# A change to a kernel

A Trainium2 kernel in Tile for eight cores. Each change is traced through the code before it is run; then its result is given, and at the end why.

## The inputs

From the reference program:

~~~python
D_MODEL = 1024
BATCH = 1
SEQ = 1024
DEPTH = 2
CTX_LEN = 256
GRID_W = 64
NA_HEADS = 4
NA_HEAD_DIM = 64
NA_WIN_ROWS = 8
NA_WIN_COLS = 16
NA_QBLOCK_COLS = 16
NA_KBLOCK_COLS = 32
MLA_HEADS = 4
MLA_NOPE_DIM = 64
MLA_ROPE_DIM = 32
MLA_V_DIM = 64
MLA_Q_RANK = 256
MLA_KV_RANK = 128
MLA_QBLOCK = 128
CM_GROUPS = 4
CM_GROUP_DIM = 64
CM_CHUNK = 128
SC_WIDTH = 256
SC_TAPS = 3
NA_WIDTH = NA_HEADS * NA_HEAD_DIM
MLA_WIDTH = MLA_HEADS * MLA_V_DIM
CM_WIDTH = CM_GROUPS * CM_GROUP_DIM
D_MIX = NA_WIDTH + MLA_WIDTH + CM_WIDTH + SC_WIDTH
IN_SIZES = (NA_WIDTH, NA_WIDTH, NA_WIDTH, NA_WIDTH,
            MLA_Q_RANK, MLA_KV_RANK, MLA_ROPE_DIM, MLA_WIDTH,
            CM_WIDTH, CM_WIDTH, CM_WIDTH,
            SC_WIDTH, SC_WIDTH, SC_WIDTH, SC_WIDTH)
D_IN = sum(IN_SIZES)
IN_SPLIT_POINTS = tuple(int(s) for s in np.cumsum(IN_SIZES)[:-1])
ROPE_BASE = 10000.0
NORM_EPS = 1e-6
NEG_INF = -1e9
kernel_name = "hybrid_headgroup_diffusion_block"
def setup_float32(seed: int = 0) -> dict:
    key = jax.random.key(0)
    ks = jax.random.split(key, 24)
    f32 = jnp.float32
    def nrm(k, shape, scale):
        return jax.random.normal(k, shape, f32) * scale
    return {
        "x": nrm(ks[0], (BATCH, SEQ, D_MODEL), 1.0),
        "c": nrm(ks[1], (BATCH, D_MODEL), 1.0),
        "ctx": nrm(ks[2], (BATCH, CTX_LEN, D_MODEL), 1.0),
        "c_ctx": nrm(ks[3], (D_MODEL,), 1.0),
        "norm_g": 1.0 + nrm(ks[4], (DEPTH, D_MODEL), 0.02),
        "w_mod": nrm(ks[5], (DEPTH, D_MODEL, 3 * D_MODEL), 0.5 * D_MODEL ** -0.5),
        "b_mod": nrm(ks[6], (DEPTH, 3 * D_MODEL), 0.01),
        "w_in": nrm(ks[7], (DEPTH, D_MODEL, D_IN), D_MODEL ** -0.5),
        "na_rpb": nrm(ks[8], (DEPTH, NA_HEADS, 2 * NA_WIN_ROWS - 1, 2 * NA_WIN_COLS - 1), 0.1),
        "mla_qn_g": 1.0 + nrm(ks[9], (DEPTH, MLA_Q_RANK), 0.02),
        "mla_w_uq": nrm(ks[10], (DEPTH, MLA_Q_RANK, MLA_HEADS * (MLA_NOPE_DIM + MLA_ROPE_DIM)), MLA_Q_RANK ** -0.5),
        "mla_kvn_g": 1.0 + nrm(ks[11], (DEPTH, MLA_KV_RANK), 0.02),
        "mla_w_ukv": nrm(ks[12], (DEPTH, MLA_KV_RANK, MLA_HEADS * (MLA_NOPE_DIM + MLA_V_DIM)), MLA_KV_RANK ** -0.5),
        "cm_ln_g": 1.0 + nrm(ks[13], (DEPTH, CM_WIDTH), 0.02),
        "cm_w_s": nrm(ks[14], (DEPTH, CM_GROUPS, CM_CHUNK, CM_CHUNK), CM_CHUNK ** -0.5),
        "cm_b_s": 1.0 + nrm(ks[15], (DEPTH, CM_GROUPS, CM_CHUNK), 0.02),
        "sc_w": nrm(ks[16], (DEPTH, SC_TAPS, SC_WIDTH), SC_TAPS ** -0.5),
        "w_out": nrm(ks[17], (DEPTH, D_MIX, D_MODEL), D_MIX ** -0.5),
        "final_g": 1.0 + nrm(ks[18], (D_MODEL,), 0.02),
    }
def setup_float32(seed=0):
    import zlib
    import numpy as np
    out = dict(_drawn_inputs(seed))
    spreads = {}
    factors = {'ctx': 4.721,
     'norm_g': 6.786,
     'b_mod': 5.656,
     'na_rpb': 64.0,
     'mla_qn_g': 45.49,
     'mla_w_uq': 4.696,
     'mla_kvn_g': 49.529,
     'cm_ln_g': 64.0,
     'cm_b_s': 64.0,
     'final_g': 8.28}
    for name, (base, spread) in spreads.items():
        noise = np.random.default_rng([zlib.crc32(name.encode()), seed]).standard_normal(out[name].shape)
        drawn = base * np.exp(spread * noise) if base else spread * noise
        out[name] = jnp.asarray(drawn.astype(out[name].dtype))
    for name, factor in factors.items():
        out[name] = (out[name] * factor).astype(out[name].dtype)
    return out
def setup_inputs():
    return {k: jnp.asarray(v).astype(jnp.bfloat16) for k, v in setup_float32(0).items()}
~~~

## The kernel

This version passes the check below. Parts that the changes do not touch are left out, as marked.

~~~python
import numpy as np
import ml_dtypes
import concourse.bass as bass
from concourse import mybir
from concourse.expressions import smin, smax
from concourse.kernels.custom_comms.mesh import tile_mesh_allgather_device
BF = mybir.dt.bfloat16
F16 = mybir.dt.float16
F32 = mybir.dt.float32
AF = mybir.ActivationFunctionType
ALU = mybir.AluOpType
AX = mybir.AxisListType
ALL = ("core_a", "core_b", "hbm")
GROUPS = [list(range(8))]
EPS = 1e-6
MLA_SCALE = 96 ** -0.5
C_AQ, C_AK, C_AV, C_AG, C_CQ, C_KV, C_BG, C_CU, C_CV, C_CG, C_DB, C_DC, C_DH, C_DG = (
    0, 256, 512, 768, 1024, 1280, 1440, 1696, 1952, 2208, 2464, 2720, 2976, 3232)
W_GROUPS = [("kv", 256, 768), ("lat", 1024, 1440), ("cv", 1952, 2208), ("dch", 2720, 3232),
            ("aq", 0, 256), ("ag", 768, 1024), ("bgcu", 1440, 1952), ("cgdb", 2208, 2720), ("dg", 3232, 3488)]
GK_F = 640
O_MV, O_MC, GV_F = 0, 260, 324
O_V, O_VC, O_HZ, O_GV, GB_F = 0, 260, 324, 340, 404
def input_shard_spec():
    return {
        "x": (None, ALL, None),
        "ctx": (None, ALL, None),
        "w_mod": (None, None, ALL),
    }
def _tables():
# ... lines 31 to 38 left out
    for i in range(8):
        a = np.tile(ang[128 * i:128 * i + 128].T, (4, 1))
# ... lines 41 to 56 left out
def kernel(tc, ins, outs):
    import contextlib
    ET = mybir.EngineType
    with contextlib.ExitStack() as es:
        es.enter_context(tc.manual_schedule(engines={ET.PE, ET.Activation, ET.DVE, ET.SP}))
        _kernel(tc, ins, outs, es)
def _kernel(tc, ins, outs, es):
    nc = tc.nc
    V, S, P, T, D = nc.vector, nc.scalar, nc.gpsimd, nc.tensor, nc.sync
# ... lines 66 to 78 left out
    dp = es.enter_context(tc.tile_pool(name="dram", bufs=1, space=bass.MemoryType.DRAM))
# ... lines 80 to 82 left out
    def bank(name=None, dt=F32, shape=(128, 512)):
        if name is None:
            rot[0] += 1
            name = ("pj", "T", "X", "T")[rot[0] % 4]
        return pp.tile(list(shape), dt, name=name, bufs=nbuf[name])
    def after(a, b, sync=True):
        cl = mybir.DependencyClass.Sync if sync else mybir.DependencyClass.NoSync
        tc.add_manual_dep(a.ins, b.ins.name, mybir.DependencyInfo(cl, mybir.DependencyReason.DATA), reason="order")
        return a
    def gather(dst, src_, name):
        tile_mesh_allgather_device(tc, dst, src_, "R p f -> S p R f", replica_groups=GROUPS, stream=name)
    vc = cp.tile([16, 128], BF, name="vc")
    vs = cp.tile([64, 128], BF, name="vs")
    vs2 = cp.tile([30, 128], BF, name="vs2")
    xcin = cp.tile([128, 2, 1024], BF, name="xcin")
    x_t = xcin[:, 0, :]
    c_t = xcin[0:32, 1, :]
    idj = cp.tile([128, 256], BF, name="idj_t")
    idh = cp.tile([128, 128], F16, name="idh_t")
    S.dma_start(out=x_t, in_=ins["x"][0, :, :])
    S.dma_start(out=idj[:], in_=idj_d[:, :])
    S.dma_start(out=c_t, in_=ins["ctx"][0, :, :])
# ... lines 105 to 108 left out
    wm = [cp.tile([128, 8, 384], BF, name="wm")]
    wm_load = D.dma_start(out=wm[0][:], in_=ins["w_mod"][0, :, :].rearrange("(k p) c -> p k c", p=128))
    uq, ukv, ws, bsb, bias = [], [], [], [], []
    def load_mla(l, dep=None):
        a = cp.tile([128, 2, 384], BF, name=f"uq{l}")
        d = D.dma_start(out=a[:], in_=ins["mla_w_uq"][l, :, :].rearrange("(k p) c -> p k c", p=128))
        uq.append(a)
        if dep is not None:
            after(d, dep)
        a = cp.tile([128, 512], BF, name=f"ukv{l}")
        D.dma_start(out=a[:], in_=ins["mla_w_ukv"][l, :, :])
        ukv.append(a)
    def load_ws(l):
        a = cp.tile([128, 4, 128], BF, name=f"ws{l}")
        D.dma_start(out=a[:], in_=ins["cm_w_s"][l, :, :, :].rearrange("g i j -> i g j"))
        ws.append(a)
    S.dma_start(out=vs[0:16, :], in_=ins["norm_g"][:, :].rearrange("l (k p) -> (l k) p", p=128))
    S.dma_start(out=vs[16:64, :], in_=ins["b_mod"][:, :].rearrange("l (k p) -> (l k) p", p=128))
# ... lines 127 to 131 left out
    zrow = cp.tile([88, 64], BF, name="zrow")
    V.memset(zrow[:], 0.0)
    t2s = []
    for l in range(2):
        t2 = dp.tile([4, 22, 64], BF, name=f"t2_{l}")
        t2s.append(t2)
    cs = cp.tile([128, 2, 160], F32, name="cs")
    W = [{}, {}]
    WO = [None, None]
    recent = [wm_load]
    def chain(d):
        if len(recent) >= 2:
            after(d, recent[-2])
        recent.append(d)
    def load_w(l, names, dep=None):
        for nm in names:
            for nm_, a, b in W_GROUPS:
                if nm == nm_:
                    t = cp.tile([128, 8, b - a], BF, name=f"w_{nm}")
                    W[l][nm] = (t, a)
                    d = D.dma_start(out=t[:], in_=ins["w_in"][l, :, a:b].rearrange("(k p) c -> p k c", p=128))
                    chain(d)
                    if dep is not None:
                        after(d, dep)
    def wcol(l, nm, col, n):
        t, a = W[l][nm]
        return lambda k: t[:, k, col - a: col - a + n]
    def load_wo(l):
        WO[l] = []
        for hf in range(2):
            t = cp.tile([128, 4, 1024], BF, name=f"wo{hf}")
            chain(D.dma_start(out=t[:], in_=ins["w_out"][l, 512 * hf:512 * hf + 512, :].rearrange("(k p) c -> p k c", p=128)))
            WO[l].append(t)
    def load_bsb(l):
        a = cp.tile([128, 2, 128], BF, name=f"bsb{l}")
        for g in range(4):
            D.dma_start(out=a[64 * (g % 2):64 * (g % 2) + 64, g // 2, :],
                        in_=ins["cm_b_s"][l, g:g + 1, :].to_broadcast([64, 128]))
        bsb.append(a)
    def load_bias(l):
        flat = t2s[l][:, :, :].rearrange("h r c -> h (r c)")
        base = rel * 128 + (10 * 64 + 15 - 127)
        win = flat[:, bass.ds(base, 640)]
        s_ = bass.AP(win.tensor, win.offset, [[1, 128], [1408, 4], [1, 640]], None, win.runtime_checks, win.dep_tracking_offset)
        b_ = cp.tile([128, 4, 640], BF, name="bias")
        chain(D.dma_start(out=b_[:], in_=s_))
        bias.append(b_)
    mask = cp.tile([128, 640], BF, name="mask")
    def mask_bias(l, E):
        for h in range(4):
            E.tensor_tensor(bias[l][:, h, :], bias[l][:, h, :], mask[:], ALU.add)
    ones = cp.tile([128, 128], BF, name="ones")
    V.memset(ones[:], 1.0)
    onesf = cp.tile([128, 128], F32, name="onesf")
    V.memset(onesf[:], 1.0)
    epst = cp.tile([128, 1], F32, name="epst")
    V.memset(epst[:], EPS)
    mhalf = cp.tile([128, 4], F32, name="mhalf")
    V.memset(mhalf[:], -0.5)
    xT = cp.tile([128, 8, 160], F32, name="xT")
    vT = cp.tile([128, 110], F32, name="vT")
    modm = [cp.tile([128, 3, 2], F32, name=f"modm{l}") for l in range(2)]
    modg = [cp.tile([128, 8, 6], F32, name=f"modg{l}") for l in range(2)]
    modv = [cp.tile([128, 24, 2], F32, name=f"modv{l}") for l in range(2)]
    Am = [cp.tile([128, 8, 2], F32, name=f"Am{l}") for l in range(2)]
    uqn = [cp.tile([128, 2, 4, 64], F16, name=f"uqn{l}") for l in range(2)]
    uqp = [cp.tile([128, 2, 4, 32], F16, name=f"uqp{l}") for l in range(2)]
    uqr = [cp.tile([128, 2, 4, 32], F16, name=f"uqr{l}") for l in range(2)]
    ukn = [cp.tile([128, 4, 64], F16, name=f"ukn{l}") for l in range(2)]
    uvs = [cp.tile([128, 4, 64], F16, name=f"uvs{l}") for l in range(2)]
    wsT = [cp.tile([128, 4, 128], BF, name=f"wsT{l}") for l in range(2)]
    wkr = cp.tile([128, 8, 64], BF, name="wkr")
    qT = cp.tile([98, 4, 160], F16, name="qT")
    qn = cp.tile([66, 4, 160], F16, name="qn")
    mh = cp.tile([128, 8, 98], F16, name="mh")
    P.memset(mh[:], 0.0)
    zpad = cp.tile([128, 2, 164], F32, name="zpad")
    hzp = cp.tile([128, 10, 8], F32, name="hzp")
    P.memset(hzp[:], 0.0)
    EK = cp.tile([98, 8, GK_F], F16, name="EK")
    EN = cp.tile([66, 8, GK_F], F16, name="EN")
    KC = cp.tile([98, 4, 8, 32], F16, name="KC")
    NC = cp.tile([66, 4, 8, 32], F16, name="NC")
    EV = cp.tile([128, 8, GV_F], F16, name="EV")
    EB = cp.tile([128, 8, GB_F], F16, name="EB")
    GV = cp.tile([128, GV_F], F16, name="GV")
    GB = cp.tile([128, GB_F], F16, name="GB")
    vcm = cp.tile([128, 2, 4, 65], F16, name="vcm")
    vcx = cp.tile([128, 2, 4, 65], F16, name="vcx")
# ... lines 221 to 223 left out
    def mod_mm(l, tag):
        pm = bank(tag, F32, (128, 3, 4))
        for j in range(3):
            for k in range(8):
                T.matmul(pm[:, j, :], lhsT=wm[l][:, k, j * 128:(j + 1) * 128],
                         rhs=cm[:, k, :, :].rearrange("p v h -> p (v h)"), start=(k == 0), stop=(k == 7))
        return pm
    def mod_out(l, pm):
        r = V.tensor_reduce(modm[l][:], pm[:].rearrange("p j (v h) -> p j v h", h=2), AX.X, ALU.add)
        gather(modg[l][:], modm[l][:].rearrange("p j v -> p (j v)"), f"m{l}")
        return r
    def mod_matvec(l):
        return mod_out(l, mod_mm(l, "pj"))
    def mod_vectors(l):
        bm = vT[:, 16 + 24 * l:40 + 24 * l]
        r = V.tensor_tensor(modv[l][:], modg[l][:].rearrange("p r (j v) -> p (r j) v", v=2),
                            bm.unsqueeze(2).to_broadcast([128, 24, 2]), ALU.add)
        V.scalar_tensor_tensor(Am[l][:], modv[l][:, 8:16, :], 1.0,
                               vT[:, 8 * l:8 * l + 8].unsqueeze(2).to_broadcast([128, 8, 2]), ALU.add, ALU.mult)
        return r
# ... lines 244 to 248 left out
    for t_, r0, n in ((EK, 96, 5120), (EN, 64, 5120), (KC, 96, 1024), (NC, 64, 1024)):
        ap = t_[r0:r0 + 2]
        D.dma_start(out=ap.rearrange("p a b -> p (a b)" if n == 5120 else "p a b c -> p (a b c)"), in_=row_d[:, 0:n])
    for hf in range(2):
        tx = bank("S", BF, (128, 1024))
        for k in range(4):
            T.transpose(tx[:, k * 128:(k + 1) * 128], x_t[:, (4 * hf + k) * 128:(4 * hf + k + 1) * 128], idb)
        (S.copy if hf else V.tensor_copy)(xT[:, 4 * hf:4 * hf + 4, 0:128], tx[:, 0:512].rearrange("p (k n) -> p k n", k=4))
    txc = bank("pj", BF, (128, 8, 32))
    for k in range(8):
# ... lines 259 to 264 left out
    th = wp.tile([128, 16], F32, name="cth")
# ... lines 266 to 268 left out
    sil = wp.tile([128, 16], F32, name="csil")
    V.reciprocal(sil[:], th[:])
    V.tensor_tensor(sil[:], sil[:], cvv, ALU.mult)
    cm = cp.tile([128, 8, 2, 2], BF, name="cmov")
# ... lines 273 to 278 left out
    def square(sq, pss, k, n, eng):
        if eng == 0:
            S.activation(sq[:, k, 0:n], xT[:, k, 0:n], AF.Square)
        else:
            V.tensor_tensor(sq[:, k, 0:n], xT[:, k, 0:n], xT[:, k, 0:n], ALU.mult)
    def square_sum(sq, pss, k, n):
        T.matmul(pss[:, 0:n], lhsT=ones[:], rhs=sq[:, k, 0:n], start=(k == 0), stop=(k == 7))
    def rms_end(pss, n):
        rb = wp.tile([128, 160], F32, name="rb")
        S.activation(rb[:, 0:n], pss[:, 0:n], AF.Ln, bias=epst[:], scale=1.0 / 1024)
        S.activation(rb[:, 0:n], rb[:, 0:n], AF.Exp, scale=-0.5)
        return rb
    sq = wp.tile([128, 8, 160], BF, name="sq")
    for k in (0, 4, 1, 5, 2, 6, 3, 7):
        square(sq, None, k, 160, 1 if k < 4 else 0)
    mmi = mod_matvec(0)
    pss = bank("X")
# ... lines 296 to 315 left out
    def mid_loads(dep):
        load_w(0, ["bgcu"], dep)
    def warm(n, tag="X"):
        t_ = bank(tag)
        for _ in range(n):
            T.matmul(t_[:], lhsT=ones[:], rhs=xcin[:, 0, 0:512], start=True, stop=True)
# ... lines 322 to 340 left out
    for l in range(2):
        first = l == 0
        N = 160 if first else 128
        hT = wp.tile([128, 8, 160], F16, name="hT")
        GK = wp.tile([96, GK_F], F16, name="GK")
        GN = wp.tile([64, GK_F], F16, name="GN")
        oT = wp.tile([128, 8, 160], BF, name="oT")
        ga, gb, gc, gd = [wp.tile([128, 2, 160], F32, name=nm) for nm in ("ga", "gb", "gc", "gd")]
# ... lines 349 to 352 left out
        for a_ in range(2):
            V.tensor_scalar(wkv_[:, :, 0, a_, 0, :], wsrc[:, :, a_, 1, :], -1.0, None, ALU.mult)
            V.tensor_copy(wkv_[:, :, 0, a_, 1, :], wsrc[:, :, a_, 0, :])
        if first:
            prep(0, V)
        mod_vectors(l)
        xc = wp.tile([128, 8, 32], F32, name="xc")
        P.tensor_tensor(xc[:], xT[:, :, 128:160], rb[:, 128:160].unsqueeze(1).to_broadcast([128, 8, 32]), ALU.mult)
        P.tensor_tensor(xc[:], xc[:], Am[l][:, :, 1:2].to_broadcast([128, 8, 32]), ALU.mult)
        P.tensor_tensor(hT[:, :, 128:160], xc[:], modv[l][:, 0:8, 1:2].to_broadcast([128, 8, 32]), ALU.add)
        if first:
            for k in (0, 4, 1, 5, 2, 6, 3, 7):
                if k >= 4:
                    S.activation(hT[:, k, 0:128], xn[1][:, k - 4, :], AF.Identity, scale=Am[l][:, k, 0:1], bias=modv[l][:, k, 0:1])
                else:
                    V.tensor_scalar(hT[:, k, 0:128], xn[0][:, k, :], Am[l][:, k, 0:1], modv[l][:, k, 0:1], ALU.mult, ALU.add)
        else:
            xr = wp.tile([128, 4, 128], F32, name="xr")
            for k in range(8):
                V.scalar_tensor_tensor(xr[:, k % 4, :], xT[:, k, 0:128], Am[l][:, k, 0:1], rb[:, 0:128], ALU.mult, ALU.mult)
                S.activation(hT[:, k, 0:128], xr[:, k % 4, :], AF.Identity, bias=modv[l][:, k, 0:1])
        if not first:
            mask_bias(1, V)
        def mm(o, w, n0, n1):
            for k in range(8):
                T.matmul(o, lhsT=w(k), rhs=hT[:, k, n0:n1], start=(k == 0), stop=(k == 7))
        def feat(nm, col, n0, n1, tiles=2, where=None):
            ps = bank(where)
            n = n1 - n0
            for t in range(tiles):
                mm(ps[:, t * n:(t + 1) * n], wcol(l, nm, col + 128 * t, 128), n0, n1)
            return ps[:, 0:tiles * n].rearrange("p (t n) -> p t n", t=tiles)
        def tok(nm, col, n, c0, c1, where=None):
            ps = bank(where)
            w = wcol(l, nm, col, n)
            for k in range(8):
                T.matmul(ps[0:c1 - c0, 0:n], lhsT=hT[:, k, c0:c1], rhs=w(k), start=(k == 0), stop=(k == 7))
            return ps[0:c1 - c0, 0:n]
        pkv = bank("T")
        mm(pkv[:, 0:160], wcol(l, "lat", C_KV, 128), 0, 160)
        sqk = wp.tile([128, 160], F32, name="sqk")
        S.activation(sqk[:], pkv[:, 0:160], AF.Square, scale=128 ** -0.5)
        pcq = feat("lat", C_CQ, 0, N, where="T")
        sqc = wp.tile([128, 2, 160], BF, name="sqc")
# ... lines 397 to 402 left out
        rl = wp.tile([128, 320], F32, name="rl")
# ... lines 404 to 406 left out
        ckvT = wp.tile([128, 160], F16, name="ckvT")
        V.tensor_tensor(ckvT[:], pkv[:, 0:160], rl[:, 0:160], ALU.mult)
        r1 = wp.tile([32, 160], F32, name="r1")
        r2 = wp.tile([32, 160], F32, name="r2")
        kr = wp.tile([32, 160], F16, name="kr")
        V.tensor_tensor(r1[:], pkv[0:32, 160:320], cs[0:32, 1, :], ALU.mult)
        V.tensor_tensor(r2[:], pkv[32:64, 160:320], cs[32:64, 0, :], ALU.mult)
        GAK = GK[:].rearrange("p (h n) -> p h n", h=4)
# ... lines 415 to 427 left out
        GAN = GN[:].rearrange("p (t u n) -> p t u n", t=2, u=2)
# ... lines 429 to 433 left out
        gather(EV[:], GV[:], f"v{l}")
        if first:
            mid_loads(gni)
        cqT = wp.tile([128, 2, 160], F16, name="cqT")
# ... lines 438 to 452 left out
        q1 = wp.tile([128, 160], F32, name="q1")
        q2 = wp.tile([128, 160], F32, name="q2")
        V.tensor_tensor(q1[:, 0:N], pr_[:, 0:N], cs[:, 1, 0:N], ALU.mult)
        V.tensor_tensor(q2[:, 0:N], pr_[:, N:2 * N], cs[:, 0, 0:N], ALU.mult)
        for j in range(2):
            (S.copy if j else V.tensor_copy)(qT[0:64, 2 * j:2 * j + 2, 0:N],
                                            pq[j][0:64, 0:2 * N].rearrange("p (h n) -> p h n", h=2))
        for h in range(4):
            V.tensor_tensor(qT[64:96, h, 0:N], q1[32 * h:32 * h + 32, 0:N], q2[32 * h:32 * h + 32, 0:N], ALU.add)
        QN = qn[0:64, :, :].rearrange("p (t u) n -> p t u n", u=2)
        if first:
            mask_bias(0, P)
        else:
            qps = feat("aq", C_AQ, 0, N, where="X")
            S.mul(QN[:, :, 0, 0:N], qps[0:64, :, :], 0.125)
            S.mul(QN[:, :, 1, 0:N], qps[64:128, :, :], 0.125)
        dcp = feat("dch", C_DC, 0, N)
        dc = w2.tile([128, 2, 160], F32, name="th")
# ... lines 471 to 473 left out
        hz = GB[:, O_HZ:O_HZ + 16].bitcast(BF).rearrange("p (q t e) -> p q t e", q=2, t=2)
        if first:
            V.tensor_tensor(zpad[:, :, 131:163], dc[:, :, 128:160], dhp[:, :, 128:160], ALU.mult)
        edges = ((1, 128), (131, 162)) if first else ((1, 128),)
        for i, (e0, e1) in enumerate(edges):
            ze = zpad[:, :, e0:e1 + 1:e1 - e0]
            V.tensor_copy(hz[:, 0, :, 2 * i:2 * i + 2], ze)
            V.tensor_tensor(hz[:, 1, :, 2 * i:2 * i + 2], ze, hz[:, 0, :, 2 * i:2 * i + 2], ALU.subtract)
        S.preload_act_table_set("gelu_and_others")
        if first:
            cvc = feat("cv", C_CV, 128, 160)
            gbi = S.activation(GB[:, O_GV:O_GV + 64], cvc.rearrange("p t n -> p (t n)"), AF.Gelu)
        gather(EB[:], GB[:], f"b{l}")
        def layer_norm(gv, vn, m):
            st = w2.tile([128, 4, 6], F32, name="lnst")
            mv = w2.tile([128, 4, 2], F32, name="lnmv")
# ... lines 490 to 493 left out
            rs = w2.tile([128, 4], F32, name="lnrs")
            P.tensor_scalar(rs[0:m, :], mv[0:m, :, 1], EPS, None, ALU.add)
            P.tensor_tensor(rs[0:m, :], rs[0:m, :], mhalf[0:m, :], ALU.pow)
            def finish():
                for g in range(4):
                    V.tensor_scalar(vn[:, g * 64:(g + 1) * 64], gv[:, g * 64:(g + 1) * 64], mv[0:m, g, 0:1], rs[0:m, g:g + 1],
                                    ALU.subtract, ALU.mult)
            return finish
        def gate_mm(nm, col, where):
            ps = feat(nm, col, 0, N, where=where)
            th = w2.tile([128, 2, 160], F32, name="th")
            S.activation(th[:, :, 0:N], ps, AF.Tanh, scale=0.5)
            return ps, th
        def gate_out(dst, ps, th):
            V.scalar_tensor_tensor(dst[:, :, 0:N], th[:, :, 0:N], 1.0, ps, ALU.add, ALU.mult)
        def gate(nm, col, dst, where="X"):
            r = gate_mm(nm, col, where)
            late.append(lambda: gate_out(dst, *r))
        late = []
        def flush():
            while late:
                late.pop(0)()
        nmx = wp.tile([128, 8], F32, name="nmx")
        vn = wp.tile([128, 256], F16, name="vn")
        nmc = wp.tile([128, 4], F32, name="nmc")
        rden = wp.tile([128, 8], F32, name="rden")
        ob = wp.tile([128, 256], F16, name="ob")
        oa = wp.tile([128, 256], F16, name="oa")
        st_ = {}
        def ctx_keys(dst, Eg, n):
            for r in range(0, 8, 4):
                V.tensor_copy(dst[0:n, :, r:r + 4, :].rearrange("p h r n -> p r h n"),
                              Eg[0:n, r:r + 4, :].rearrange("p r (h c) -> p r h c", h=4)[:, :, :, 128:160])
        nmh = wp.tile([128, 8, 2], F32, name="nmh")
        def spin(o, n):
            for _ in range(n):
                T.matmul(o, lhsT=ones[:], rhs=xcin[:, 0, 0:o.shape[1]], start=True, stop=True)
        def s1(k):
            u, j = H[k]
            sp = bank("S")
            spin(sp[:], {0: 4, 3: 1}.get(k, 0))
            if u is None:
                for e in range(2):
                    h = 2 * j + e
                    T.matmul(sp[:, 256 * e:256 * e + 256].rearrange("p (r n) -> p r n", r=8), lhsT=qT[0:96, h, 0:128],
                             rhs=EK[0:96, :, h * 160 + 128:h * 160 + 160], start=True, stop=True)
            elif u[0] == 0:
                h = u[1]
                T.matmul(sp[:].rearrange("p (r n) -> p r n", r=4), lhsT=qT[0:96, h, 0:128],
                         rhs=EK[0:96, 4 * j:4 * j + 4, h * 160:h * 160 + 128], start=True, stop=True)
            else:
                h = u[1]
                q = qn[0:64, h, 0:128]
                if j == 0:
                    T.matmul(sp[:, 0:512], lhsT=jrev, rhs=bias[l][:, h, 0:512], start=True, stop=False)
                    T.matmul(sp[:, 0:512].rearrange("p (r n) -> p r n", r=4), lhsT=q,
                             rhs=EN[0:64, bass.ds(sbt, 4), h * 160:h * 160 + 128], start=False, stop=True)
                else:
                    T.matmul(sp[:, 0:128], lhsT=jrev, rhs=bias[l][:, h, 512:640], start=True, stop=False)
                    T.matmul(sp[:, 0:128], lhsT=q, rhs=EN[0:64, bass.ds(sbt + 4, 1), h * 160:h * 160 + 128].rearrange("p r n -> p (r n)"),
                             start=False, stop=True)
                    T.matmul(sp[:, 128:384].rearrange("p (r n) -> p r n", r=8), lhsT=q,
                             rhs=EN[0:64, :, h * 160 + 128:h * 160 + 160], start=True, stop=True)
            st_["s", k] = sp
        def mx(k):
            u, j = H[k]
            sp = st_["s", k]
            if u is None:
                V.tensor_reduce(nmc[:, 2 * j:2 * j + 2], sp[:].rearrange("p (h n) -> p h n", h=2), AX.X, ALU.max, negate=True)
            else:
                n = 384 if u[0] == 1 and j == 1 else 512
                V.tensor_reduce(nmh[:, 4 * u[0] + u[1], j:j + 1], sp[:, 0:n], AX.X, ALU.max, negate=True)
        def hl(b):
            x, h = b
            c0, r0 = 4 * x + h, (96, 64)[x]
            nm = nmx[:, c0:c0 + 2]
            V.tensor_tensor(nm, nmh[:, c0:c0 + 2, 0], nmh[:, c0:c0 + 2, 1], ALU.min)
            if x == 0:
                V.tensor_tensor(nm, nm, nmc[:, h:h + 2], ALU.min)
            V.tensor_scalar(mh[:, c0:c0 + 2, r0], nm, 0.0625, None, ALU.mult)
            V.scalar_tensor_tensor(mh[:, c0:c0 + 2, r0 + 1], nm, 0.0625, mh[:, c0:c0 + 2, r0], ALU.mult, ALU.subtract)
        def rt(b):
            x, h = b
            r0 = (96, 64)[x]
            pm = bank("X", F32, (128, 2, 128))
            for j in range(2):
                T.matmul(pm[0:r0 + 2, j, :], lhsT=mh[:, 4 * x + h + j, 0:r0 + 2], rhs=idh[:], start=True, stop=True)
            st_["r", b] = pm
        def rc(b):
            x, h = b
            r0 = (96, 64)[x]
            S.copy((qT, qn)[x][r0:r0 + 2, h:h + 2, 0:128], st_["r", b][r0:r0 + 2, :, :])
        CH = (((0, 4), (4, 8), (8, 10)), ((0, 4), (4, 7)))
        def s2(u, c):
            x, h = u
            b0, b1 = CH[x][c]
            sp = bank("T", F32, (128, 4, 128))
            for b in range(b0, b1):
                o = sp[:, b - b0, :]
                if x == 0:
                    k = EK[:, b, h * 160:h * 160 + 128] if b < 8 else KC[:, h, 4 * (b - 8):4 * (b - 8) + 4, :].rearrange("p r n -> p (r n)")
                    T.matmul(o, lhsT=k, rhs=qT[:, h, 0:128], start=True, stop=True)
                elif b < 5:
                    T.matmul(o, lhsT=bias[l][:, h, b * 128:(b + 1) * 128], rhs=jrev, start=True, stop=False)
                    T.matmul(o, lhsT=EN[:, bass.ds(sbt + b, 1), h * 160:h * 160 + 128].rearrange("p r n -> p (r n)"),
                             rhs=qn[:, h, 0:128], start=False, stop=True)
                else:
                    T.matmul(o, lhsT=NC[:, h, 4 * (b - 5):4 * (b - 5) + 4, :].rearrange("p r n -> p (r n)"), rhs=qn[:, h, 0:128],
                             start=True, stop=True)
            if c == 0:
                st_["p", u] = w2.tile([128, (10, 7)[x], 128], F16, name=("ptm", "ptn")[x])
            S.activation(st_["p", u][:, b0:b1, :], sp[:, 0:b1 - b0, :], AF.Exp)
        def pv_(u):
            x, h = u
            pt = st_["p", u]
            po = bank("pj")
            spin(po[:, 128:512], (1, 1, 1, 2, 2, 2, 2, 2)[U.index(u)] if first else (1, 1, 1, 2, 2, 0, 0, 0)[U.index(u)])
            n = (10, 7)[x]
            for b in range(n):
                if x == 0:
                    vv = EV[:, b, h * 65:(h + 1) * 65] if b < 8 else vcm[:, b - 8, h, :]
                else:
                    vv = (EB[:, bass.ds(sbt + b, 1), h * 65:(h + 1) * 65].rearrange("p r n -> p (r n)") if b < 5
                          else vcx[:, b - 5, h, :])
                T.matmul(po[:, 0:65], lhsT=pt[:, b, :], rhs=vv, start=(b == 0), stop=(b == n - 1))
            st_["o", u] = po
        def ev_(u):
            x, h = u
            col = 4 * x + h
            po = st_["o", u]
            V.reciprocal(rden[:, col:col + 1], po[:, 64:65])
            S.activation((ob, oa)[x][:, h * 64:(h + 1) * 64], po[:, 0:64], AF.Copy, scale=rden[:, col:col + 1])
        def fold_t(x, t):
            tt = bank("X", F16, (128, 128))
            T.transpose(tt[:], (ob, oa)[x][:, t * 128:(t + 1) * 128], idh[:])
            st_["f", x, t] = tt
        def fold_o(x, t):
            gt, kt = ((gb, 2), (ga, 0))[x]
            V.scalar_tensor_tensor(oT[:, kt + t, 0:128], st_["f", x, t][:], 0.5, gt[:, t, 0:128], ALU.mult, ALU.mult)
        def ctx_pre(Eg, off, nm):
            vcf = wp.tile([128, 2, 8, 32], F16, name="vcf")
            V.tensor_copy(vcf[:].rearrange("p t r n -> p r t n"), Eg[:, :, off:off + 64].rearrange("p r (t n) -> p r t n", t=2))
            st_["vcf", nm] = vcf
        def ctx_t(nm):
            t_ = bank("X", F16, (128, 4, 128))
            for kb in range(2):
                for t in range(2):
                    T.transpose(t_[:, 2 * kb + t, :], st_["vcf", nm][:, t, 4 * kb:4 * kb + 4, :].rearrange("p r n -> p (r n)"), idh[:])
            st_["vct", nm] = t_
        def ctx_out(dst, nm):
            S.copy(dst[:, :, :, 0:64], st_["vct", nm][:].rearrange("p (k t) (u c) -> p k (t u) c", k=2, u=2))
        def sgu_mm(vn_, rhs, n):
            ps = bank("X")
            psv = ps[:, 0:2 * n].rearrange("p (t n) -> p t n", t=2)
            for g in range(4):
                T.matmul(psv[64 * (g % 2):64 * (g % 2) + 64, g // 2, :], lhsT=vn_[:, g * 64:(g + 1) * 64], rhs=rhs[:, g, :],
                         start=True, stop=True)
            st_["sgu"] = psv
        def sgu_out(bsrc, n, n0):
            so = [w2.tile([128, 128], F32, name="so") for _ in range(2)]
            for t in range(2):
                V.scalar_tensor_tensor(so[t][:, 0:n], st_["sgu"][:, t, :], vT[:, 90 + 2 * l + t:91 + 2 * l + t], bsrc[:, t, :],
                                       ALU.mult, ALU.add)
            for t in range(2):
                V.scalar_tensor_tensor(oT[:, 4 + t, n0:n0 + n], so[t][:, 0:n], 0.5, gc[:, t, n0:n0 + n], ALU.mult, ALU.mult)
        def chunk_pre():
            st_["wsTc"] = cp.tile([128, 4, 32], BF, name="wsTc")
            V.tensor_copy(st_["wsTc"][:], wsT[0][:, :, bass.ds(dof, 32)])
            st_["bsc"] = cp.tile([128, 2, 32], BF, name="bsc")
            V.tensor_copy(st_["bsc"][:], bsb[0][:, :, bass.ds(dof, 32)])
        def chunk_gvf():
            st_["gvf"] = wp.tile([128, 2, 4, 32], F16, name="gvf")
            V.tensor_copy(st_["gvf"][:].rearrange("p t r n -> p r t n"),
                          EB[:, bass.ds(chv, 4), O_GV:O_GV + 64].rearrange("p r (t n) -> p r t n", t=2))
        def chunk_t():
            t_ = bank("X", F16, (128, 2, 128))
            for t in range(2):
                T.transpose(t_[:, t, :], st_["gvf"][:, t, :, :].rearrange("p r n -> p (r n)"), idh[:])
            st_["gvt"] = t_
        def chunk_copy():
            st_["gvc"] = wp.tile([128, 256], F32, name="gv")
            S.copy(st_["gvc"][:], st_["gvt"][:].rearrange("p t n -> p (t n)"))
        def chunk_norm():
            st_["vnc"] = wp.tile([128, 256], F16, name="vnc")
            st_["vncf"] = layer_norm(st_["gvc"][:], st_["vnc"][:], 128)
        def conv_in():
            hv = EB[:, :, O_HZ:O_HZ + 16].bitcast(BF)
            V.tensor_tensor(hzp[:, 1:9, :], hv[:, :, 0:8], hv[:, :, 8:16], ALU.add)
            hl_ = hzp[:].rearrange("p s (t e) -> p s t e", t=2)
            V.tensor_copy(zpad[:, :, 0:1], hl_[:, bass.ds(pidv, 1), :, 1:2].rearrange("p s t e -> p (s t) e"))
            V.tensor_copy(zpad[:, :, 129:130], hl_[:, bass.ds(pidv + 2, 1), :, 0:1].rearrange("p s t e -> p (s t) e"))
            if first:
                V.tensor_copy(zpad[:, :, 130:131], hl_[:, bass.ds(pidv, 1), :, 3:4].rearrange("p s t e -> p (s t) e"))
                V.tensor_copy(zpad[:, :, 163:164], hl_[:, bass.ds(pidv + 2, 1), :, 2:3].rearrange("p s t e -> p (s t) e"))
        nz = 162 if first else 128
        def cw(i):
            return vT[:, 78 + 6 * l + 2 * i:80 + 6 * l + 2 * i].unsqueeze(2).to_broadcast([128, 2, nz])
        def conv_first():
            y = wp.tile([128, 2, 162], F32, name="cy")
            z = wp.tile([128, 2, 162], F32, name="cz")
            P.tensor_tensor(y[:, :, 0:nz], zpad[:, :, 0:nz], cw(0), ALU.mult)
            for i in (1, 2):
                P.tensor_tensor(z[:, :, 0:nz], zpad[:, :, i:nz + i], cw(i), ALU.mult)
                P.tensor_tensor(y[:, :, 0:nz], y[:, :, 0:nz], z[:, :, 0:nz], ALU.add)
            st_["cy"] = y
        def conv_rest():
            y = st_["cy"]
            V.scalar_tensor_tensor(oT[:, 6:8, 0:128], y[:, :, 0:128], 0.5, gd[:, :, 0:128], ALU.mult, ALU.mult)
            if first:
                V.scalar_tensor_tensor(oT[:, 6:8, 128:160], y[:, :, 130:162], 0.5, gd[:, :, 128:160], ALU.mult, ALU.mult)
        def c_mm(br):
            sp = bank("X")
            for h in range(4):
                o = sp[32 * h:32 * h + 32, 0:256].rearrange("p (r n) -> p r n", r=8)
                if br == 0:
                    T.matmul(o, lhsT=qn[0:64, h, 128:160], rhs=EN[0:64, :, h * 160 + 128:h * 160 + 160],
                             start=True, stop=True, tile_position=(0, 32 * h))
                else:
                    T.matmul(o, lhsT=qT[0:96, h, 128:160], rhs=EK[0:96, :, h * 160 + 128:h * 160 + 160],
                             start=True, stop=True, tile_position=(0, 32 * h))
            st_["cs", br] = sp
        def c_soft(br):
            sp = st_["cs", br]
            nm = wp.tile([128, 3], F32, name=f"cnm{br}")
            V.tensor_reduce(nm[:, 0:1], sp[:, 0:256], AX.X, ALU.max, negate=True)
            pr = wp.tile([128, 256], F16, name=f"prc{br}")
            S.activation(pr[:], sp[:, 0:256], AF.Exp, bias=nm[:, 0:1], accum_out=nm[:, 1:2])
            st_["c", br] = pr, nm
        def c_norm(br):
            pr, nm = st_["c", br]
            V.reciprocal(nm[:, 2:3], nm[:, 1:2])
            V.tensor_scalar(pr[:], pr[:], nm[:, 2:3], None, ALU.mult)
        def c_t(br):
            tt = bank("X", F16, (128, 2, 128))
            for b in range(2):
                T.transpose(tt[:, b, :], st_["c", br][0][:, b * 128:(b + 1) * 128], idh[:])
            st_["ct", br] = tt
        def c_tc(br):
            pt = wp.tile([128, 2, 128], F16, name=f"ptc{br}")
            V.tensor_copy(pt[:], st_["ct", br][:])
            st_["cp", br] = pt
        def c_pv(br):
            vx = (vcx, vcm)[br]
            po = bank("X")
            for h in range(4):
                for kb in range(2):
                    T.matmul(po[0:32, h * 64:(h + 1) * 64], lhsT=st_["cp", br][:, kb, 32 * h:32 * h + 32],
                             rhs=vx[:, kb, h, 0:64], start=(kb == 0), stop=(kb == 1))
            st_["co", br] = po
        def c_ev(br):
            oc = wp.tile([32, 256], F16, name=f"oc{br}")
            S.copy(oc[:], st_["co", br][0:32, 0:256])
            st_["oc", br] = oc
        def c_ft(br):
            tt = bank("X", F16, (128, 2, 128))
            for t in range(2):
                T.transpose(tt[:, t, 0:32], st_["oc", br][:, t * 128:(t + 1) * 128], idh[0:32, 0:32])
            st_["cf", br] = tt
        def c_fold(br):
            gt, kt = (ga, 0) if br == 0 else (gb, 2)
            V.scalar_tensor_tensor(oT[:, kt:kt + 2, 128:160], st_["cf", br][:, :, 0:32], 0.5, gt[:, :, 128:160], ALU.mult, ALU.mult)
        def ws_t(l_):
            t = bank("X", BF, (128, 4, 128))
            for g in range(4):
                T.transpose(t[:, g, :], ws[l_][:, g, :], idb)
            st_["ws"] = t
        def ws_out(l_):
            S.copy(wsT[l_][:], st_["ws"][:])
        def db_mm():
            ps = bank("X")
            for t in range(2):
                mm(ps[:, t * N:(t + 1) * N], wcol(l, "cgdb", C_DB + 128 * t, 128), 0, N)
            st_["db"] = ps
        def db_out():
            V.tensor_tensor(gd[:, :, 0:N], gd[:, :, 0:N], st_["db"][:, 0:2 * N].rearrange("p (t n) -> p t n", t=2), ALU.mult)
        def late_loads():
            load_w(0, ["cgdb"], gbi)
            load_w(0, ["dg", "ag"])
            load_ws(0)
            load_mla(1)
            load_ws(1)
            t = cp.tile([128, 8, 384], BF, name="wm")
            wm.append(t)
            chain(D.dma_start(out=t[:], in_=ins["w_mod"][1, :, :].rearrange("(k p) c -> p k c", p=128)))
            load_bsb(0)
            load_bsb(1)
            load_wo(0)
            load_w(1, ["lat", "kv", "dch", "cv", "aq", "bgcu", "cgdb", "dg", "ag"])
        if first:
            late_loads()
        M = [(0, h) for h in range(4)]
        Nn = [(1, h) for h in range(4)]
        U = [M[0], M[1], Nn[0], Nn[1], M[2], M[3], Nn[2], Nn[3]]
        def F(f, *a):
            return lambda: f(*a)
        def nop():
            pass
        def ag_mm():
            st_["ag"] = gate_mm("ag", C_AG, "X")
        def ag_out():
            gate_out(ga, *st_["ag"])
        def mod1_mm():
            st_["mod1"] = mod_mm(1, "X")
        def mod1_out():
            mod_out(1, st_["mod1"])
        ctxv = [(False, [F(ctx_pre, EB, O_VC, "n")]), (True, [F(ctx_t, "n"), F(ctx_out, vcx, "n")])]
        conv = (False, [conv_in, conv_first, nop, nop, nop, nop, conv_rest])
        sgux = (True, [F(sgu_mm, vn, wsT[l], 128), F(sgu_out, bsb[l], 128, 0)])
        def cg_mm():
            st_["cg"] = gate_mm("cgdb", C_CG, "X")
        def cg_out():
            gate_out(gc, *st_["cg"])
            gx()
        def dg_mm():
            st_["dg"] = gate_mm("dg", C_DG, "X")
        def dg_out():
            gate_out(gd, *st_["dg"])
        def bg_mm():
            st_["bg"] = gate_mm("bgcu", C_BG, "X")
        def bg_out():
            gate_out(gb, *st_["bg"])
        bgj = (True, [bg_mm, bg_out])
        cgj = (True, [cg_mm, cg_out])
        dgj = (True, [dg_mm, dg_out])
        agj = (True, [ag_mm, ag_out])
        dbj = (True, [db_mm, db_out])
        if first:
            def cj(br, n):
                return ((True, [F(c_mm, br), F(c_soft, br), F(c_norm, br)]), (True, [F(c_t, br), F(c_tc, br)]),
                        (True, [F(c_pv, br), F(c_ev, br)]), (True, [F(c_ft, br), F(c_fold, br)]))[n]
            jobs = [bgj, cj(1, 0), ctxv[0], cgj, ctxv[1], (False, [chunk_gvf]), (True, [chunk_t, chunk_copy, chunk_norm, nop, nop, lambda: st_["vncf"]()]),
                    cj(0, 0), dgj, cj(1, 1), agj, (True, [F(ws_t, 0), F(ws_out, 0)]), dbj, cj(0, 1), conv, cj(1, 2),
                    (False, [chunk_pre]), sgux, cj(0, 2),
                    (True, [lambda: sgu_mm(st_["vnc"], st_["wsTc"], 32), lambda: sgu_out(st_["bsc"], 32, 128)]),
                    cj(1, 3), cj(0, 3), (False, [F(prep, 1, P)]), (True, [mod1_mm, mod1_out]), (True, [F(ws_t, 1), F(ws_out, 1)])]
        else:
            def vn_stats():
                st_["vnf"] = layer_norm(gv[:], vn[:], 128)
            jobs = [bgj, ctxv[0], (False, [vn_stats, nop, lambda: st_["vnf"]()]), cgj, ctxv[1], dgj, (False, [conv_in, conv_first]), agj, sgux, dbj,
                    (False, [conv_rest])]
        active = []
        def point():
            for a in list(active):
                a.pop(0)()
                if not a:
                    active.remove(a)
            while jobs:
                x_, stages = jobs.pop(0)
                stages = list(stages)
                stages.pop(0)()
                if stages:
                    active.append(stages)
                if x_:
                    break
        def gx():
            V.tensor_tensor(gc[:, :, 0:N], gc[:, :, 0:N], gu[:, :, 0:N], ALU.mult)
        pw = {}
        def w_out(cts, ks):
            for k in ks:
                for j, ct in enumerate(cts):
                    T.matmul(pw[cts][:, N * j:N * j + N], lhsT=WO[l][k // 4][:, k % 4, ct * 128:(ct + 1) * 128], rhs=oT[:, k, 0:N],
                             start=(k == ORD[0] and j == 0), stop=(k == ORD[-1] and j == len(cts) - 1))
        ORD = (6, 7, 2, 3, 0, 4, 5, 1) if first else (4, 5, 6, 7, 2, 0, 3, 1)
        B0, B1, B2 = (0, 1, 2), (3, 4, 5), (6, 7)
        H = [(None, 0), (None, 1)] + [(u, j) for u in U for j in range(2)]
        if first:
            for k in range(3):
                s1(k)
            mx(0)
            s1(3)
            cvp = tok("cv", C_CV, 256, 0, 128, "pj")
            gv = wp.tile([128, 256], F32, name="gv")
            S.activation(gv[:], cvp, AF.Gelu)
            mx(1)
            s1(4)
            mx(2)
            s1(5)
            vn_finish = layer_norm(gv[:], vn[:], 128)
            qps = feat("aq", C_AQ, 0, N, where="X")
            for k in (3, 4, 5):
                mx(k)
            hl(U[0])
            V.tensor_scalar(QN[:, :, 0, 0:N], qps[0:64, :, :], 0.125, None, ALU.mult)
            S.mul(QN[:, :, 1, 0:N], qps[64:128, :, :], 0.125)
            ups = feat("bgcu", C_CU, 0, N, where="pj")
            gu = wp.tile([128, 2, 160], F32, name="gu")
            S.activation(gu[:, :, 0:N], ups, AF.Gelu)
            S.preload_act_table_set("exp_and_others")
            rt(U[0])
            rc(U[0])
            for k in (6, 7, 8):
                s1(k)
            ctx_keys(KC, EK, 96)
            ctx_keys(NC, EN, 64)
            for k in range(6, 8):
                mx(k)
                s1(k + 3)
            ctx_pre(EV, O_MC, "m")
            ctx_t("m")
            ctx_out(vcm, "m")
            vn_finish()
        else:
            for k in range(3):
                s1(k)
            cvp = tok("cv", C_CV, 256, 0, 128, "pj")
            gv = wp.tile([128, 256], F32, name="gv")
            S.activation(gv[:], cvp, AF.Gelu)
            mx(0)
            s1(3)
            mx(1)
            s1(4)
            ups = feat("bgcu", C_CU, 0, N, where="X")
            gu = wp.tile([128, 2, 160], F32, name="gu")
            S.activation(gu[:, :, 0:N], ups, AF.Gelu)
            S.preload_act_table_set("exp_and_others")
            for k in range(2, 6):
                mx(k)
                s1(k + 3)
            hl(U[0])
            rt(U[0])
            rc(U[0])
            mx(6)
            s1(9)
            mx(7)
            s1(10)
            ctx_keys(KC, EK, 96)
            ctx_pre(EV, O_MC, "m")
            jobs.insert(0, (False, [F(ctx_keys, NC, EN, 64)]))
            jobs.insert(0, (False, [F(ctx_t, "m"), F(ctx_out, vcm, "m")]))
        for i in range(8):
            s2(U[i], 0)
            s2(U[i], 1)
            for k in (2 * i + 8, 2 * i + 9):
                if k < 18:
                    mx(k)
            if not first and i >= 6:
                B = (B0, B1)[i - 6]
                pw[B] = bank("S")
                w_out(B, ORD[0:6])
            point()
            pad = [] if first else [nop]
            if first and i % 2 == 0 and i < 6:
                hl(U[i + 2])
                jobs.insert(0, (True, [F(rt, U[i + 2]), F(rc, U[i + 2])]))
            if i > 0:
                pv_(U[i - 1])
                ev_(U[i - 1])
                if i % 2 == 0:
                    x_, h_ = U[i - 1]
                    jobs.insert(0, (first, pad + [F(fold_t, x_, h_ // 2), F(fold_o, x_, h_ // 2)]))
            if not first and i % 2 == 0 and i < 6:
                hl(U[i + 2])
                jobs.insert(0, (False, [nop, F(rt, U[i + 2]), F(rc, U[i + 2])]))
            point()
            for k in (2 * i + 11, 2 * i + 12):
                if k < 18:
                    s1(k)
            if U[i][0] == 0:
                s2(U[i], 2)
            point()
        if first:
            for B in (B0, B1, B2):
                pw[B] = bank("S")
            w_out(B0, ORD[0:4])
            point()
            while jobs or active:
                point()
            pv_(U[7])
            ev_(U[7])
            w_out(B1, ORD[0:4])
            w_out(B2, ORD[0:4])
            for B in (B0, B1, B2):
                w_out(B, ORD[4:7])
        else:
            pw[B2] = bank("S")
            w_out(B2, ORD[0:6])
            while jobs or active:
                point()
            pv_(U[7])
            ev_(U[7])
            for B in (B0, B1, B2):
                w_out(B, ORD[6:7])
        fold_t(U[7][0], U[7][1] // 2)
        fold_o(U[7][0], U[7][1] // 2)
        sq = wp.tile([128, 8, 160], BF, name="sq")
        pss = bank("X")
        def residual(cts):
            for j, ct in enumerate(cts):
                o_ = N * j
                V.scalar_tensor_tensor(xT[:, ct, 0:128], pw[cts][:, o_:o_ + 128], modv[l][:, 16 + ct, 0:1], xT[:, ct, 0:128],
                                       ALU.mult, ALU.add)
                if first:
                    V.scalar_tensor_tensor(xT[:, ct, 128:160], pw[cts][:, o_ + 128:o_ + 160], modv[l][:, 16 + ct, 1:2],
                                           xT[:, ct, 128:160], ALU.mult, ALU.add)
                square(sq, pss, ct, N, 0)
        S.preload_act_table_set("natural_log_exp_and_others")
        for B in (B0, B1, B2):
            w_out(B, ORD[7:])
        residual(B0)
        residual(B1)
        residual(B2)
        wt = bank("T")
        for ct in B0 + B1 + B2:
            if first:
                T.matmul(wt[:, 0:256], lhsT=ones[:], rhs=xcin[:, 0, 0:256], start=True, stop=True)
            square_sum(sq, pss, ct, N)
        if first:
            warm(9)
        rb = rms_end(pss, N)
        if first:
            load_bias(1)
            load_wo(1)
    yT = wp.tile([128, 8, 160], F16, name="hT")[:, :, 0:128].bitcast(BF)
    ytb = wp.tile([128, 8, 160], BF, name="oT")[:].rearrange("p a b -> p (a b)")
    for half in range(2):
        for k in range(4 * half, 4 * half + 4):
            V.scalar_tensor_tensor(yT[:, k, :], xT[:, k, 0:128], vT[:, 64 + k:65 + k], rb[:, 0:128], ALU.mult, ALU.mult)
        yt = ytb[:, half * 512:(half + 1) * 512]
        tp = bank("pj", BF, (128, 512))
        for k in range(4):
            T.transpose(tp[:, k * 128:(k + 1) * 128], yT[:, half * 4 + k, :], idb)
        S.copy(yt, tp[:])
        Y = cp.tile([128, 8, 512], BF, name=("w_kv", "w_dch")[half])
        gather(Y[:], yt, f"f{half}")
        D.dma_start(out=out[0, :, half * 512:(half + 1) * 512].rearrange("(r p) d -> p r d", p=128), in_=Y[:])
~~~

## The check

Each version is built for the chip and then run in the instruction-level simulator with its race detector on. The run must end, and the outputs must be finite and agree with the reference within bounds. A version can fail by a data race, a semaphore race, a deadlock, NaN or inf, wrong values, a read of memory that it has not written, or a refusal by the build. The simulator fills memory that was never written with NaN and refuses most reads of bytes that still belong to an earlier tile. Tile gives a tile its slot at its first write; tiles of one tag take their slots in the order in which the code first writes them, while other ready work may be reordered; a deadlock over slots is found when the kernel is built.

## Change 1, to the kernel above

~~~diff
--- before.py
+++ after.py
@@ -607,7 +607,7 @@
             x, h = u
             pt = st_["p", u]
             po = bank("pj")
-            spin(po[:, 128:512], (1, 1, 1, 2, 2, 2, 2, 2)[U.index(u)] if first else (1, 1, 1, 2, 2, 0, 0, 0)[U.index(u)])
+            spin(po[:, 128:512], (1, 1, 1, 2, 2, 2, 0, 0)[U.index(u)] if first else (1, 1, 1, 2, 2, 0, 0, 0)[U.index(u)])
             n = (10, 7)[x]
             for b in range(n):
                 if x == 0:
@@ -848,12 +848,12 @@
         def gx():
             V.tensor_tensor(gc[:, :, 0:N], gc[:, :, 0:N], gu[:, :, 0:N], ALU.mult)
         pw = {}
-        def w_out(cts, ks):
+        def w_out(cts, ks, n0=0, n1=N):
             for k in ks:
                 for j, ct in enumerate(cts):
-                    T.matmul(pw[cts][:, N * j:N * j + N], lhsT=WO[l][k // 4][:, k % 4, ct * 128:(ct + 1) * 128], rhs=oT[:, k, 0:N],
-                             start=(k == ORD[0] and j == 0), stop=(k == ORD[-1] and j == len(cts) - 1))
-        ORD = (6, 7, 2, 3, 0, 4, 5, 1) if first else (4, 5, 6, 7, 2, 0, 3, 1)
+                    T.matmul(pw[cts][:, N * j + n0:N * j + n1], lhsT=WO[l][k // 4][:, k % 4, ct * 128:(ct + 1) * 128], rhs=oT[:, k, n0:n1],
+                             start=(k == ORD[0] and j == 0 and n0 == 0), stop=(k == ORD[-1] and j == len(cts) - 1))
+        ORD = (2, 0, 3, 6, 7, 4, 5, 1) if first else (4, 5, 6, 7, 2, 0, 3, 1)
         B0, B1, B2 = (0, 1, 2), (3, 4, 5), (6, 7)
         H = [(None, 0), (None, 1)] + [(u, j) for u in U for j in range(2)]
         if first:
@@ -926,6 +926,10 @@
             for k in (2 * i + 8, 2 * i + 9):
                 if k < 18:
                     mx(k)
+            if first and i == 6:
+                for B in (B0, B1, B2):
+                    pw[B] = bank("S")
+                    w_out(B, ORD[0:2], 0, 128)
             if not first and i >= 6:
                 B = (B0, B1)[i - 6]
                 pw[B] = bank("S")
@@ -953,17 +957,19 @@
             point()
         if first:
             for B in (B0, B1, B2):
-                pw[B] = bank("S")
-            w_out(B0, ORD[0:4])
+                w_out(B, ORD[2:3], 0, 128)
             point()
             while jobs or active:
                 point()
+            for B in (B0, B1, B2):
+                w_out(B, ORD[0:3], 128, 160)
+            for B in (B0, B1):
+                w_out(B, ORD[3:5])
             pv_(U[7])
             ev_(U[7])
-            w_out(B1, ORD[0:4])
-            w_out(B2, ORD[0:4])
+            w_out(B2, ORD[3:5])
             for B in (B0, B1, B2):
-                w_out(B, ORD[4:7])
+                w_out(B, ORD[5:7])
         else:
             pw[B2] = bank("S")
             w_out(B2, ORD[0:6])
~~~

### Trace

1. The diff, hunk by hunk.
 - `pv_`: the `spin` counts for l=0, U indices 6 and 7, go from 2 to 0. This touches tag `pj`, columns 128:512 of `po`.
 - `w_out`: gains `n0=0, n1=N`. It affects the output columns `N*j+n0:N*j+n1`, the `oT` columns and the `start` flag.
 - `ORD` for l=0 becomes (2, 0, 3, 6, 7, 4, 5, 1).
 - Loop, l=0, i=6: three tiles of tag `S` are taken, with k=2 and k=0 multiplied on columns 0:128.
 - Tail, l=0: k=3 on 0:128, the job drain, k=2,0,3 on 128:160, k=6,7 for B0 and B1, `pv_`/`ev_`, k=6,7 for B2, then k=4,5 for all. The old `bank("S")` lines and `ORD[0:4]` calls go.

2. `spin` with n=0 issues no matmul. Does anything read `po[:, 128:512]`? `ev_` reads `po[:, 64:65]` and `po[:, 0:64]`, and the loop in `pv_` writes `po[:, 0:65]` with `start=(b == 0)`. The spins' own writes were never read. They came before that start matmul on the same engine and carried `start=True` themselves, so no bit state depended on them. No reader's wait goes with them either, because the next `po` reader waits on the `pv_` matmuls. Closed.

3. Does the default `n1=N` bind the right value? `def w_out` stands inside `for l in range(2)`, after `N = 160 if first else 128`, so it binds 160 at l=0 and 128 at l=1. At l=1 every call uses the defaults, the output slice is again `N*j : N*j+128`, and `n0 == 0` holds. The l=1 flags and ORD are unchanged.

4. Coverage at l=0, for each of B0, B1, B2.
 - k=2 and 0: columns 0:128 at i=6, columns 128:160 after the drain (`ORD[0:3]`).
 - k=3: 0:128 after the loop, 128:160 after the drain.
 - k=6 and 7 (`ORD[3:5]`): full width, B0 and B1 before `pv_(U[7])`, B2 after.
 - k=4 and 5 (`ORD[5:7]`): full width. k=1 (`ORD[7:]`): full width in the unchanged line after `fold_o`.
 Each pair of k and column is added exactly once, eight terms per column.

5. Do the PSUM bits suit the split? The `S` tile is [128, 512] F32, one 2 KiB bank; j=0,1,2 occupy 0:160, 160:320, 320:480. The first matmul is k=2, j=0, n0=0 with `start=True`. The Trainium skill's PSUM page says a first matmul clears the written-bits of the whole bank over the quadrants it writes, and a later one without the flag overwrites where the bit is clear and adds where it is set. M is 128, so all four quadrants are cleared. Then j=1 at 160:288 and j=2 at 320:448 find clear bits and overwrite; k=0 adds to the three ranges; k=3 adds.

6. Continuing with the context columns: `w_out(B, ORD[0:3], 128, 160)` starts with k=2 and n0=128, so `n0 == 0` is false and no second clear occurs. A clear here would have lost the partial sums of 0:128. Columns 128:160, 288:320 and 448:480 still have clear bits, since only 0:128 of each j was written; k=2 overwrites, k=0 and 3 add. Then k=6 at full width finds all bits set and adds everywhere. `stop` occurs only at k=1 and last j. The result is finite and complete.

7. Are there three `S` slots at i=6, and are they free? The count sits in the left-out lines (`nbuf`), but the old tail held `pw[B0]`, `pw[B1]`, `pw[B2]` live together until `residual`, so at least three exist. The other printed `S` users are the initial transposes and `s1`. In the loop `s1` runs k=11,12 at i=0, 13,14 at i=1, 15,16 at i=2 and 17 at i=3. The readers `mx(2*i+8)`, `mx(2*i+9)` end with 16,17 at i=4. All score tiles therefore have their last reader before i=6. From i=6 to `residual` every printed job asks for `X`, `s2` for `T`, `pv_` for `pj`. The body of `prep` is left out; the verdict does not guess at it. No slot cycle is visible.

8. Is `oT[:, 2, 0:128]` written before the read at i=6? U is M0, M1, N0, N1, M2, M3, N2, N3. At i=2, U[1]=M1 inserts `fold_t(0,0)`, `fold_o(0,0)` at the front of `jobs`; the second `point()` of i=2 runs `fold_t`, the third runs `fold_o`, which writes `oT[:, 2, 0:128]`. At i=4, U[3]=N1 inserts the pair for (1,0). It goes ahead of the `rt`/`rc` job, since that was inserted at 0 earlier; its `fold_o` runs at the third `point()` of i=4 and writes `oT[:, 0, 0:128]`. Both precede the new matmuls in program order.

9. Is k=3 ready after the loop? At i=6, U[5]=M3 inserts (0,1), which is folded by the third `point()` of i=6 into `oT[:, 3, 0:128]`. The new read follows i=7. The old order had k=6,7 first here, which needed `conv_rest`; now those wait until the drain has emptied `jobs` and `active`.

10. Columns 128:160 after the drain: `c_fold(0)` writes `oT[:, 0:2, 128:160]`, `c_fold(1)` writes `oT[:, 2:4, 128:160]`, `conv_rest` writes `oT[:, 6:8]` in both ranges, and the two `sgu_out` calls write `oT[:, 4:6]` at 0:128 and 128:160. All are jobs in the l=0 list and finish in `while jobs or active`. `oT[:, 1, 0:128]` comes from `fold_o` of U[7]=(1,3), after `ev_(U[7])`, and k=1 is still last. `pv_(U[7])` needs the `ptn` tile of `s2(U[7])` at i=7; nothing changed there.

11. Could the early matmuls deadlock through the weight load? k=2,0,3 use `WO[0][0]`, tile `wo0`, loaded in `late_loads()`, which runs before the loop. Ahead of it on the SP queue are `cgdb` (after `gbi`, an early activation), `dg`, `ag`, the `ws`, `uq`, `ukv` and `bsb` loads, and `wm`. The second `wm` waits for the readers of `wm[0]`, which are `mod_matvec(0)` before the layer loop, and through `chain` for the `dg` load. None of these waits on PE work at or after i=6. The layer 1 weights that reuse layer 0 slots are queued behind `wo0` and `wo1`. No cycle.

12. Races: the added matmuls read `oT` columns 0:128 while later DVE jobs write 128:160 of the same rows. The bytes are disjoint, and all accesses go through tracked tiles whose semaphores are generated. The three `S` banks are not read by another engine until `residual`, which follows the last `w_out`. Operands stay BF16 from SBUF on the moving and stationary sides, moving widths are 128, 32 or 160, and each output stays in one bank. PE neighbours at i=6 are `s2` (tag `T`), `pv_` (tag `pj`) and point jobs (tag `X`), with their own banks.

13. Weighing: no fault was found in the flags, coverage, slots or producers. The riskiest new access is the `start=False` write of columns 128:160 long after the bank was opened; `start=(k == ORD[0] and j == 0 and n0 == 0)` closes it, since the single clear leaves those bits clear and no second clear follows. A remaining doubt is an unseen `S` user in `prep`. The forecast is a pass.

Verdict before the run: it passes the check (chance of passing: 91 in 100).

### Result

The version passed the check.

## Why change 1 passed

A near version read memory that it had not written, or went out of bounds:

~~~text
concourse.bass_interp.WorkerFailure: Worker process crashed during simulation: 1 (exit code 1), 2 (exit code 1), 3 (exit code 1), 4 (exit code 1), 5 (exit code 1), 6 (exit code 1), 7 (exit code 1), 8 (exit code 1)
Worker 1 raised RuntimeError: Attempt to read data for sbuf tensor oT_367 (id: 74) accessed memory that's partially uninitialized
(The other workers' errors are in this exception's `raised`, and on stderr.)
~~~

From that version to this one:

~~~diff
--- before.py
+++ after.py
@@ -849,9 +849,9 @@
             V.tensor_tensor(gc[:, :, 0:N], gc[:, :, 0:N], gu[:, :, 0:N], ALU.mult)
         pw = {}
-        def w_out(cts, ks):
+        def w_out(cts, ks, n0=0, n1=N):
             for k in ks:
                 for j, ct in enumerate(cts):
-                    T.matmul(pw[cts][:, N * j:N * j + N], lhsT=WO[l][k // 4][:, k % 4, ct * 128:(ct + 1) * 128], rhs=oT[:, k, 0:N],
-                             start=(k == ORD[0] and j == 0), stop=(k == ORD[-1] and j == len(cts) - 1))
+                    T.matmul(pw[cts][:, N * j + n0:N * j + n1], lhsT=WO[l][k // 4][:, k % 4, ct * 128:(ct + 1) * 128], rhs=oT[:, k, n0:n1],
+                             start=(k == ORD[0] and j == 0 and n0 == 0), stop=(k == ORD[-1] and j == len(cts) - 1))
         ORD = (2, 0, 3, 6, 7, 4, 5, 1) if first else (4, 5, 6, 7, 2, 0, 3, 1)
         B0, B1, B2 = (0, 1, 2), (3, 4, 5), (6, 7)
@@ -930,5 +930,5 @@
                 for B in (B0, B1, B2):
                     pw[B] = bank("S")
-                    w_out(B, ORD[0:2])
+                    w_out(B, ORD[0:2], 0, 128)
             if not first and i >= 6:
                 B = (B0, B1)[i - 6]
@@ -958,8 +958,10 @@
         if first:
             for B in (B0, B1, B2):
-                w_out(B, ORD[2:3])
+                w_out(B, ORD[2:3], 0, 128)
             point()
             while jobs or active:
                 point()
+            for B in (B0, B1, B2):
+                w_out(B, ORD[0:3], 128, 160)
             for B in (B0, B1):
                 w_out(B, ORD[3:5])
~~~

Opening the output banks at i=6 could most easily have broken on the context columns of `oT`. Before that read, only `fold_o` has filled rows 2 and 0, and it writes `0:128`. Columns `128:160` come from `c_fold(1)` and `c_fold(0)`, jobs `cj(1, 3)` and `cj(0, 3)`. Each `point()` starts at most one job marked True. With the six inserted `rt` and fold jobs, those two start at points 23 and 24 of the loop's 24, while the new read comes after point 18.

The line that keeps it right is `w_out(B, ORD[0:2], 0, 128)`. The near version called `w_out(B, ORD[0:2])` with `rhs=oT[:, k, 0:N]` and N = 160. Its message, "sbuf tensor oT_367 ... partially uninitialized", fits a tile filled in `0:128` only. It names no instruction, so the matmul on row 2, first in program order, is the likely one.

The held-back columns follow in `w_out(B, ORD[0:3], 128, 160)`, after the drain. There `n0 == 0` in the start flag prevents a second clear. By the Trainium skill's PSUM page, a first matmul clears the written-bits of the whole bank, and later ones overwrite where the bit is clear. Each column therefore still gets eight terms.

On a chip. No chip run of this version is shown, and a pass in the simulator leaves that open.

The trace in hindsight. The forecast was right. One clause is false: step 10 says that the writers finish in `while jobs or active`. By the same count of points, `conv_rest` and `c_fold(1)` run at point 24, the loop's last, both `sgu_out` calls run earlier, and `c_fold(0)` runs at the `point()` between the loop and that `while`. All still precede the reads after the drain, so the forecast does not suffer. Steps 8 and 10 decided it: step 8 shows `oT[:, 2, 0:128]` and `oT[:, 0, 0:128]` written before i=6, and step 10 rightly places the writers of `128:160` among jobs that have ended once the drain is over. The trace did not count the points that show full width would fail at i=6; the near version's run supplies that. Steps 5 and 6 on the bits agree with the passing values.

Step 7 rested on `nbuf` and part of `prep`, both left out, and step 11 on pool sizes not printed. The pass settles those doubts for the build and the simulator: no slot cycle was found.

To carry over. When an accumulation is moved ahead of a job queue, count the queue's points to find which columns of the operand are already written. Split the matmul at that boundary, with one clearing flag per bank.
